# A change to a kernel

A Trainium2 kernel in raw Bass. Each change is traced through the code before it is run; then its result is given, and at the end why.

## The inputs

From the reference program:

~~~python
D_MODEL = 1024
BATCH = 1
SEQ = 512
DEPTH = 2
N_EVEN = (DEPTH + 1) // 2
N_ODD = DEPTH // 2
GLA_HEADS = 4
GLA_DK = 64
GLA_DV = 128
GLA_GATE_RANK = 16
GLA_GATE_TAU = 16.0
GLA_CHUNK = 64
DSA_HEADS = 4
DSA_HEAD_DIM = 128
IDX_HEADS = 8
IDX_DIM = 64
DSA_TOPK = 256
POOL_WINDOWS = (2, 4, 8, 16)
POOL_GROUPS = 4
POOL_CH = 128
SB_HEADS = 4
SB_HEAD_DIM = 128
BLOCK_Q = 128
ROPE_THETA = 10000.0
NORM_EPS = 1e-6
D_FF = ((8 * D_MODEL + 3 * 256 - 1) // (3 * 256)) * 256
AB_SPLITS = (GLA_HEADS * GLA_DK, GLA_HEADS * GLA_DK, GLA_HEADS * GLA_DV, GLA_GATE_RANK,
             GLA_HEADS * GLA_DV,
             DSA_HEADS * DSA_HEAD_DIM, DSA_HEADS * DSA_HEAD_DIM, DSA_HEADS * DSA_HEAD_DIM,
             IDX_HEADS * IDX_DIM, IDX_DIM, IDX_HEADS)
AB_IN = sum(AB_SPLITS)
D_MIX_AB = GLA_HEADS * GLA_DV + DSA_HEADS * DSA_HEAD_DIM
CD_SPLITS = (POOL_GROUPS * POOL_CH, SB_HEADS * SB_HEAD_DIM, SB_HEADS * SB_HEAD_DIM,
             SB_HEADS * SB_HEAD_DIM)
def setup_inputs(seed=0):
    out = dict(first_inputs(seed))
    for name, value in second_inputs(seed + 1).items():
        if name != "x":
            out[name + "_2"] = value
    for name, value in third_inputs(seed + 2).items():
        if name != "x":
            out[name + "_3"] = value
    return out
def setup_inputs(seed=0):
    import zlib
    import numpy as np
    out = dict(_drawn_inputs(seed))
    spreads = {}
    factors = {'gla_gate_b': 8.0,
     'dsa_q_norm': 3.217,
     'dsa_k_norm': 3.867,
     'ctx_3': 8.0,
     'c_ctx_3': 8.0,
     'b_mod_3': 8.0,
     'g_pre_mix_3': 7.602,
     'g_post_mix_3': 7.729,
     'g_pre_mlp_3': 7.663,
     'g_post_mlp_3': 8.0,
     'ret_decay_logit_3': 8.0,
     'sgu_w_s_3': 3.231,
     'sgu_b_s_3': 8.0,
     'sgu_norm_3': 8.0,
     'w_branch_a_3': 3.412,
     'w_branch_b_3': 3.709}
    for name, (base, spread) in spreads.items():
        noise = np.random.default_rng([zlib.crc32(name.encode()), seed]).standard_normal(out[name].shape)
        drawn = base * np.exp(spread * noise) if base else spread * noise
        out[name] = __import__('jax').numpy.asarray(drawn.astype(out[name].dtype))
    for name, factor in factors.items():
        out[name] = (out[name] * factor).astype(out[name].dtype)
    return out
~~~

## The kernel

This version passes the check below. Parts that the changes do not touch are left out, as marked.

~~~python
from contextlib import ExitStack, contextmanager
import numpy as np
import concourse.bass as bass
from concourse import mybir
F32 = mybir.dt.float32
F32R = mybir.dt.float32r
I32 = mybir.dt.int32
ALU = mybir.AluOpType
ACT = mybir.ActivationFunctionType
AX = mybir.AxisListType
P = 128
S = 512
D = 1024
KD = D // P
NB = S // P
# ... lines 16 to 19 left out
EPS = 1e-6
# ... lines 21 to 31 left out
FIRST_ROWS = (0, 2, 4, 6, 8, 14, 16, 18, 20, 22, 24, 26, 28, 34, 36, 38)
CHUNK = 64
NCH = S // CHUNK
CONV = 31
def square_constants():
# ... lines 37 to 39 left out
    cb, sb = np.zeros((P, P)), np.zeros((P, P))
    for g in range(2):
        s = slice(64 * g, 64 * g + 64)
        cb[s, s] = np.cos(a64)
        sb[s, s] = -np.sin(a64)
    norm = 1.0 / np.sqrt(S * 64.0)
    out = {
# ... lines 47 to 57 left out
        "dft_sin": sb * norm,
    }
    return {k: np.asarray(v, np.float32) for k, v in out.items()}
SQUARES = list(square_constants())
def other_constants():
    p = np.arange(P)
    inv = lambda half: (10000.0 ** (-np.arange(half) / half)).astype(np.float32)
    sel = np.zeros((P, 4, P))
    for h in range(4):
        sel[h::32, h] = 1
    t = np.arange(16)
    return {
        "reset": np.tile((np.arange(S) % CHUNK != 0).astype(np.float32), (P, 1)),
        "count": np.tile(np.stack([1.0 / np.minimum(t + 1, 2 ** (g + 1)) for g in range(4)]).reshape(1, 64), (P, 1)),
        "sel": sel.reshape(P, 4 * P),
        "freq_q": inv(64)[p % 64][:, None],
        "freq_i": inv(32)[p % 32][:, None],
        "sign_q": np.where(p < 64, 1.0, -1.0)[:, None],
        "sign_i": np.where(p % 64 < 32, -1.0, 1.0)[:, None],
        "eps": np.full((P, 1), EPS),
        "eps_squared": np.full((P, 1), EPS * EPS),
        "one": np.ones((P, 1)),
        "pick": np.tile(np.eye(4).reshape(1, 16), (P, 1)),
        "pick_wide": np.tile(np.eye(4, 32).reshape(1, 128), (P, 1)),
    }
SELF_W, CTX_W = 896, 640
def late_constants():
    p = np.arange(P)[:, None]
    x = np.arange(SELF_W)[None, :]
    d = x - 384 - p
    y = np.arange(CTX_W)[None, :]
    rows = np.repeat(np.arange(S // 64, dtype=np.float32), 64)
    cols = np.tile(np.arange(64, dtype=np.float32), S // 64)
    freqs = (np.float32(10000.0) ** (-np.arange(32, dtype=np.float32) / 32)).astype(np.float32)
    ang = np.concatenate([rows[:, None] * freqs, cols[:, None] * freqs], axis=-1).astype(np.float64).T
# ... lines 93 to 105 left out
VECTORS = [
    ("mix_norm", 2 * D), ("ffn_norm", 2 * D), ("ada_b", 2 * 6 * D), ("gla_gate_b", 256), ("gla_out_norm", P),
    ("dsa_q_norm", P), ("dsa_k_norm", P), ("pool_scale", 4 * P), ("sb_q_norm", P), ("sb_k_norm", P),
    ("norm_mix_2", 2 * D), ("norm_ffn_2", 2 * D), ("norm_final_2", D), ("m_conv_w_2", 4 * D), ("m_conv_b_2", D),
    ("m_head_norm_2", D), ("c_b_in_2", 2 * D), ("c_dw_w_2", CONV * D), ("c_dw_b_2", D), ("c_ln_g_2", D),
    ("c_ln_b_2", D), ("c_b_out_2", D), ("f_conv_w_2", 2 * 3 * 2 * FF), ("f_conv_b_2", 2 * 2 * FF),
    ("b_mod_3", 6 * D), ("g_pre_mix_3", D), ("g_post_mix_3", D), ("g_pre_mlp_3", D), ("g_post_mlp_3", D),
]
VCOL = {}
NV = 0
for _name, _n in VECTORS:
    VCOL[_name] = NV
    NV += _n // P
# ... lines 119 to 142 left out
    name, kind, tiles, kt = stage
# ... lines 144 to 150 left out
    for name, kind, tiles, _ in STAGES:
# ... lines 152 to 157 left out
def mixing_keys():
    k = [("ss", 0), ("bc", 0)]
# ... lines 160 to 170 left out
    k += [("ss", 1), ("bc", 1), ("ss", 2), ("bc", 2)]
    k += [("stat_s", t) for t in range(8)] + [("z", 0, j) for j in range(NB)]
    for slot in range(SB_SLOTS):
        k += [("z", SB_SCORES[slot], j) for j in range(NB)] if slot in SB_SCORES else []
        k += [("cum", SB_SUMS[slot], j) for j in range(NB)] if slot in SB_SUMS else []
        k += [("sb", SB_VALUES[slot])] if slot in SB_VALUES else []
        k += [("pool", g) for g in SB_POOLS.get(slot, ())]
    k += [("sb", 3)]
    k += [("ss", 3), ("bc", 3), ("ss", 4), ("bc", 4)]
# ... lines 180 to 188 left out
    k += [("ss", 5), ("bc", 5), ("ss", 6), ("bc", 6), ("ssc", 0), *(("dw", t) for t in range(KD)), ("lnm", 0), ("lnv", 0), ("ss", 7), ("bc", 7)]
    k += [("ss", 8), ("ss", 9), ("bc", 9), ("bc", 8)]
# ... lines 191 to 231 left out
    def bank(self, key):
        return self.banks[:, self.number[key] % RING, :]
# ... lines 234 to 238 left out
    def emptied(self, key):
        n = self.number[key]
        return self.empty_sem[n % RING], n // RING + 1
class Chip:
    def __init__(self, nc, ctx, dram):
        self.dram = dram
        def sb(name, shape, dt=F32):
            return ctx.enter_context(nc.sbuf_tensor(name, shape, dt))
        def sem(name):
            return ctx.enter_context(nc.semaphore(name))
        self.x = sb("x_tiles", [P, KD * S])
        self.w = sb("weight_ring", [P, RING * SLOT])
        self.w_hi = sb("weight_hi", [P, SPLIT_RING * SLOT], F32R)
        self.w_lo = sb("weight_lo", [P, SPLIT_RING * SLOT], F32R)
        with ExitStack() as rows:
# ... lines 254 to 259 stand in the diff
        with ExitStack() as rounded:
            self.h_r = rounded.enter_context(nc.sbuf_tensor("h_rounded", [P, KD * S], F32R))
            self.relu_r = rounded.enter_context(nc.sbuf_tensor("relu_hi", [P, (F3T - 4) * S], F32R))
            with ExitStack() as raw:
                self.relu_raw = raw.enter_context(nc.sbuf_tensor("relu_raw", [P, (POOL - F3T + 4) * S], F32))
            self.rest_r = rounded.enter_context(nc.sbuf_tensor("relu_lo", [P, (POOL - F3T + 4) * S], F32R))
        with ExitStack() as mlstm:
            mlstm.enter_context(nc.sbuf_tensor("below_m_lo", [P, (KD + 36) * S], F32))
            self.m_lo = mlstm.enter_context(nc.sbuf_tensor("m_lo", [P, KD * S], F32R))
        self.h_lo = sb("h_lo", [P, KD * S], F32R)
        self.mid_hi = sb("mid_hi", [P, FT * S], F32R)
# ... lines 271 to 287 stand in the diff
        banks = [ctx.enter_context(nc.psum_tensor(n, [P, RING, S], F32)) for n in ("proj_banks", "mix_banks")]
        self.proj = Ring(banks[0], sem("proj_full"), [sem(f"proj_empty{i}") for i in range(RING)], projection_keys())
        self.mix = Ring(banks[1], sem("mix_full"), [sem(f"mix_empty{i}") for i in range(RING)], mixing_keys())
        self.landed = [sem(f"w_landed{i}") for i in range(RING)]
        self.first_rows = [sem(f"first_row{i}") for i in range(len(FIRST_ROWS))]
        self.ada_landed = [sem(f"ada_landed{i}") for i in range(ADA_RING)]
        self.sem = {n: sem(n) for n in (
            "x_loaded", "c_loaded", "constants", "squares_in", "setup", "late", "pool_loaded", "dft_loaded", "cond_loaded", "ctx_loaded", "late_tables", "act_chain", "dve_chain",
            "sq_summed", "rstd_ready", "cond_ready", "pos_ready", "trig_ready", "ada_used", "ada_copied", "ada_first", "mod_ready", "sq_ready", "xn_ready", "h_ready",
# ... lines 297 to 301 left out
            "x_ready", "r_normed", "ctx_sq", "ctx_scaled", "hc_ready", "final_sq", "final_summed", "final_sum", "vs_var", "vs_std", "vs_ready", "lg_abs", "lg_ready", "table_arg", "table_ready",
# ... lines 303 to 312 left out
        self.third = {self.first_split[SPLIT_UP[r]] + 2: at for r, at in THIRD.items()}
    def T(self, i, n=1):
        return self.pool[:, i * S:(i + n) * S]
# ... lines 316 to 319 left out
    def ada_slot(self, row):
        q = row % ADA_RING
        if q < ADA_RING - 1:
            return self.ada[:, q * D:(q + 1) * D]
        return self.cond[:, D:2 * D] if row < 80 else self.T(56, 2)
    def ada_has_landed(self, row):
        return self.ada_landed[row % ADA_RING], 16 * (row // ADA_RING + 1)
    def last_mid(self, n, raw=None, rows=None):
        raw, rows = raw or self.relu_raw, rows or self.ada
        return raw[:, (28 + n) * S:(29 + n) * S] if n < 2 else rows[:, (2 + n) * S:(3 + n) * S]
# ... lines 330 to 360 left out
    def q_scale(self, h):
        return self.small[:, 192 + NB * h:192 + NB * (h + 1)]
    def k_scale(self, h):
        return self.small[:, 176 + NB * h:176 + NB * (h + 1)]
# ... lines 365 to 380 left out
    def gain_row(self, n, p):
        return self.ada[:, 2 * D + p * S:2 * D + (p + 1) * S] if n == 0 else self.sq_const[:, 2 * P + p * S:2 * P + (p + 1) * S]
# ... lines 383 to 392 left out
    def held(self, name, n):
        if name == "ro" and n >= 5:
            return tuple(self.relu_r[:, at * S:(at + 2) * S] for at in (4 * (n - 5), 4 * (n - 5) + 2))
        if name == "dnr" and n == F3T - 1:
            return tuple(self.h_r[:, at * S:(at + 2) * S] for at in (4, 6))
# ... lines 398 to 400 left out
    def first_up(self, t):
        return tuple(self.rest_r[:, (at - F3T + 4) * S:(at + 2 - F3T + 4) * S] for at in (43 + 4 * t, 45 + 4 * t))
# ... lines 403 to 422 left out
    def hi(self, n):
        if n in self.third:
            at = self.third[n][0]
            return self.mid_hi[:, at * S:(at + 2) * S]
        return self.w_hi[:, (n % SPLIT_RING) * SLOT:(n % SPLIT_RING + 1) * SLOT]
    def lo(self, n):
        if n in self.third:
            at = self.third[n][1]
# ... lines 431 to 435 left out
    def const(self, name):
        at = 0
        for k, v in other_constants().items():
            if k == name:
                return self.other[:, at:at + v.shape[1]]
            at += v.shape[1]
        raise KeyError(name)
    def v(self, name, k=0, n=1):
        return self.vec[:, VCOL[name] + k:VCOL[name] + k + n]
    def m(self, layer, part, k=0, n=1):
        at = 48 * layer + 8 * part + k
        return self.mod[:, at:at + n]
    def g(self, use, k=0, n=1):
# ... lines 449 to 460 left out
    def link(self, ins):
        self.done(ins, self.chain)
    def done(self, ins, sem):
        ins.then_inc(sem, 1)
        self.eng.wait_ge(sem, self.next(sem))
# ... lines 466 to 472 left out
PLAIN = {4: ("norm_mix_2", 0), 5: ("norm_ffn_2", 0), 6: ("norm_mix_2", 8), 7: ("norm_ffn_2", 8)}
PLAIN_SPLIT = (4, 5, 7)
SQ0, RSTD = 44, 54
# ... lines 476 to 479 left out
def sync_program(nc, sp, c):
# ... lines 481 to 489 left out
    for stage in STAGES:
        name, kind, tiles, kt = stage
        first, total = c.first_chunk[name], chunks_of(stage)
# ... lines 493 to 502 left out
        for n in range(RING if looped else total):
# ... lines 504 to 506 left out
            if first + n == 1:
                sp.dma_start(c.sq_const[:, :], d["squares"]).then_inc(s["squares_in"], 16)
# ... lines 509 to 528 left out
    _, kind, tiles, kt = STAGE[name]
# ... lines 530 to 536 left out
def gpsimd_program(nc, pool, c):
    d, s = c.dram, c.sem
    row = lambda ap: ap.partition_broadcast(P)
    pool.dma_start(c.cond[:, 0:D], row(d["c"])).then_inc(s["c_loaded"], 16)
# ... lines 541 to 568 left out
    pool.dma_start(c.cond[:, 0:D], row(d["c_3"])).then_inc(s["cond_loaded"], 16)
    pool.dma_start(c.cond[:, D:2 * D], row(d["c_ctx_3"])).then_inc(s["cond_loaded"], 16)
# ... lines 571 to 580 left out
    pool.wait_ge(*c.mix.filled(("ss", 9)))
# ... lines 582 to 591 left out
    pool.dma_start(c.sgu_b, row(d["sgu_b"])).then_inc(s["dft_loaded"], 16)
def tensor_program(nc, pe, c):
    s, proj, mix, T, H, X = c.sem, c.proj, c.mix, c.T, c.H, c.X
    mm = nc.tensor.matmul
    def open_bank(ring, key):
        pe.wait_ge(*ring.may_fill(key))
        return ring.bank(key)
    def feature_tile(name, t, rhs, n=S, ready=None):
        bank = open_bank(proj, (name, t))
        per = pieces(STAGE[name][3])
# ... lines 602 to 642 left out
    def part_step(name, t, k, hi, lo, first=0):
        n, w = c.first_split[name] + t, slice(k * P, (k + 1) * P)
        bank = open_bank(proj, (name, t)) if k == first else proj.bank((name, t))
        if k == first:
            pe.wait_ge(s["w_split"], n + 1)
        for m, (stationary, moving) in enumerate(((c.hi, hi), (c.hi, lo), (c.lo, hi))):
# ... lines 649 to 651 left out
    def pair_step(name, k, hi, lo, first=0):
        for t in range(2):
            part_step(name, t, k, hi, lo, first)
    def split_loop(name, hi, lo, ready, norm=None, started=False):
        _, _, tiles, kt = STAGE[name]
        per = pieces(kt)
        use0, split0 = proj.number[(name, 0)], c.first_split[name]
        def four_tiles(i, first=0):
            home = split0 + (4 * len(per) if first == 0 else 0)
            for j in range(first, 4):
# ... lines 662 to 664 left out
                for q, size in enumerate(per):
                    n = j * len(per) + q
                    pe.wait_ge(s["w_split"], i * (4 * len(per)) + (split0 + n + 1))
                    for b in range(size):
                        if j == 0 and ready is not None and ready(k) is not None:
                            pe.wait_ge(*ready(k))
                        w = slice(b * P, (b + 1) * P)
# ... lines 672 to 685 left out
    def split_feature_tile(name, t, hi, lo):
        bank, n = open_bank(proj, (name, t)), c.first_split[name] + t
        pe.wait_ge(s["w_split"], n + 1)
        for k in range(KD):
            w = slice(k * P, (k + 1) * P)
# ... lines 691 to 726 left out
        bank = open_bank(mix, key) if first == 0 else mix.bank(key)
# ... lines 728 to 732 left out
    def hold_clock(bank, count):
        for _ in range(count):
            mm(bank, c.square("ones"), c.sq_const[:, 0:S], start=True, stop=True)
    def keep_clock(bank):
        for _ in range(3):
# ... lines 738 to 745 stand in the diff
                row_sums(r, T(SQ0 + k), k == 0, k == KD - 1)
# ... lines 747 to 752 stand in the diff
            keep_clock(open_bank(mix, ("bc", r)))
# ... lines 754 to 769 stand in the diff
    def h_tok(k, t):
        return c.h[:, k * S + t * P:k * S + (t + 1) * P]
    pe.wait_ge(s["constants"], 16 * 2)
    norm(0)
    pe.wait_ge(s["squares_in"], 16)
    for t in range(5):
        feature_tile(*(("iq", t) if t < 4 else ("ik", 0)), H, ready=h_ready(0))
        if t == 4:
            pe.wait_ge(s["setup"], 16 * 4)
            for n in range(NB):
                bank = open_bank(proj, ("iw", n))
                for k in range(KD):
                    last = mm(bank[:, 0:8], h_tok(k, n), c.wsmall[:, 32 * k + 16:32 * k + 24], start=k == 0, stop=k == 7)
                last.then_inc(proj.full_sem, 1)
            bank = open_bank(proj, ("glow", 0))
            for k in range(KD):
                last = mm(bank[0:16, :], c.wsmall[:, 32 * k:32 * k + 16], H(k), start=k == 0, stop=k == 7)
# ... lines 787 to 808 left out
    for t in range(2):
        mm(open_bank(mix, ("gate", t)), c.gate_up[0:16, t * P:(t + 1) * P], T(53)[0:16, :], start=True, stop=True) \
# ... lines 811 to 818 left out
        bank = open_bank(mix, ("kdt", t))
# ... lines 820 to 822 left out
    def gla_scores(h):
        bank, r = open_bank(mix, ("att", h)), 64 * (h % 2)
        for n in range(NB):
            w = slice(n * P, (n + 1) * P)
# ... lines 827 to 830 left out
        bank = open_bank(mix, ("kv", t, e))
# ... lines 832 to 837 left out
    def gla_values(h):
# ... lines 839 to 841 left out
        bank = open_bank(mix, ("o", h))
        for n in range(NB):
            w = slice(n * P, (n + 1) * P)
            mm(bank[:, w], T(30 + n)[:, h * P:(h + 1) * P], T(ATT[h])[:, w], start=n == 0, stop=False, skip_group_check=True)
            for ch in (2 * n, 2 * n + 1):
                if ch > 0:
                    w = slice(ch * CHUNK, (ch + 1) * CHUNK)
                    last = mm(bank[:, w], T(5 + 2 * t, 2)[r:r + 64, ch * P:(ch + 1) * P], T(26 + t)[r:r + 64, w],
                              start=False, stop=ch == NCH - 1, skip_group_check=True)
        last.then_inc(mix.full_sem, 1)
    def gate_half(t, half):
        bank = proj.bank(("gr", t)) if half else open_bank(proj, ("gr", t))
# ... lines 854 to 859 left out
    def gla_step(key):
# ... lines 861 to 869 left out
        if kind == "stat_o":
            bank = open_bank(mix, ("stat_o", 0))
            for h in range(4):
                pe.wait_ge(*mix.emptied(("o", h)))
                for j in range(NB):
                    last = mm(bank[32 * h:32 * h + 32, 0:P], c.const("pick_wide")[:, 32 * j:32 * j + 32], T(ATT[h])[:, j * P:(j + 1) * P],
                              start=j == 0, stop=j == NB - 1)
            last.then_inc(mix.full_sem, 1)
        if kind == "bc_o":
            bank, r = open_bank(mix, ("bc_o", t)), slice(32 * t, 32 * t + 4)
            pe.wait_ge(s["gla_var"], 1)
            for j in range(NB):
                last = mm(bank[:, j * P:(j + 1) * P], c.const("sel")[r, j * P:(j + 1) * P], T(52)[r, P:2 * P], start=True, stop=True)
# ... lines 883 to 885 left out
    for t in range(9):
        if t < 8:
            feature_tile(*dsa_key(t), H)
        if 1 <= t <= 8:
            pe.wait_ge(*proj.emptied(dsa_key(t - 1)))
            bank, squares = open_bank(mix, ("stat_d", t - 1)), T(48 + (t - 1) % 2)
# ... lines 892 to 902 left out
    def out_step(k, tiles=(0, 1)):
# ... lines 904 to 974 left out
        bank = open_bank(mix, ("sb", h))
# ... lines 976 to 995 left out
    for t in range(1, 9):
# ... lines 997 to 999 left out
        bank, squares = open_bank(mix, ("stat_s", t - 1)), T(20 + (t - 1) % 2)
        if t <= 4:
            mm(bank, c.square("ones"), squares, start=True, stop=True).then_inc(mix.full_sem, 1)
# ... lines 1003 to 1012 left out
    for k in (0, 1, 4, 5):
        pe.wait_ge(*mix.emptied(("pool", k) if k < 4 else ("sb", k - 4)))
# ... lines 1015 to 1018 left out
    for t in range(2):
        for k in (3, 6, 7):
            if t == 0:
                pe.wait_ge(*mix.emptied(("pool", k) if k < 4 else ("sb", k - 4)))
# ... lines 1023 to 1031 left out
        bank = open_bank(proj, key)
# ... lines 1033 to 1037 left out
    bank = open_bank(mix, ("acol", 0))
    for j in range(NB):
        last = nc.tensor.transpose(bank[:, 4 * j:4 * j + 4], T(29)[0:4, j * P:(j + 1) * P], c.square("ident")[0:4, 0:4])
# ... lines 1041 to 1044 left out
        for n, row in enumerate((T(31), T(28))):
# ... lines 1046 to 1051 left out
    def values(h):
        p = c.m_score(h)
        for n in range(3):
            bank = open_bank(mix, ("mn", h, n) if n < 2 else ("md", h))
            for j in range(NB):
                if n == 0:
                    pe.wait_ge(*mix.emptied(("ms", h, j)))
                if n == 0 and j == 0:
                    pe.wait_ge(*proj.emptied(("mv", NB * (h // 2) + NB - 1)))
                v = T(8 + 2 * j, 2)[:, (2 * h + n) * P:(2 * h + n + 1) * P] if n < 2 else c.square("ones")
                last = mm(bank[:, P * j:S], v, p[:, TRI[j]:TRI[j + 1]], start=j == 0, stop=j == NB - 1, skip_group_check=True)
            last.then_inc(mix.full_sem, 1)
# ... lines 1064 to 1101 left out
        bank = open_bank(mix, ("dw", t - 1))
# ... lines 1103 to 1116 left out
    def final_norms(q):
# ... lines 1118 to 1122 left out
        if q == 1:
            for n, (r, at) in enumerate(((9, 3), (8, 1))):
                pe.wait_ge(s["rstd_ready"], 8 + n + 1)
# ... lines 1126 to 1175 left out
        bank = open_bank(mix, ("grow", n))
# ... lines 1177 to 1187 left out
        bank = open_bank(mix, ("four", t))
# ... lines 1189 to 1193 left out
        bank = open_bank(mix, ("sgu", t))
# ... lines 1195 to 1201 left out
    with pe.Fori(0, 4) as i:
        for j in range(12):
# ... lines 1204 to 1207 left out
            at, count = ((0, KD), (0, KD), (0, KD), (0, 4), (4, 2), (6, 2))[g]
# ... lines 1209 to 1218 left out
        chunks, first = STAGE[name][3] // 2, c.first_split[name]
# ... lines 1220 to 1247 left out
    def half_turned(half):
        pe.wait_ge(s["h10_diag"], 2 * half + 2)
        for b in range(4):
            bank = open_bank(mix, ("ht", half, b))
            for k in range(2 * b, 2 * b + 2):
                for t in range(2 * half, 2 * half + 2):
                    at = k % 2 * 256 + t % 2 * P
                    last = mm(bank[:, at:at + P], X(k)[:, t * P:(t + 1) * P], c.token_scale(t), start=True, stop=True)
            last.then_inc(mix.full_sem, 1)
    def half_pair(half):
        cols = slice(256 * half, 256 * (half + 1))
        for k in range(KD):
            pe.wait_ge(s["h10_hi"], KD * half + k + 1)
            w = slice(k * P, (k + 1) * P)
            for t in range(2):
# ... lines 1263 to 1265 left out
                for n, part in enumerate(c.first_up(t)):
                    mm(bank[:, cols], part[:, w], hi10(k)[:, cols], start=k + n == 0, stop=False, skip_group_check=True)
    def half_rest(half):
        cols = slice(256 * half, 256 * (half + 1))
        for n, k in enumerate(REST_ORDER):
            pe.wait_ge(s["h10_lo"], KD * half + n + 1)
            for t in range(2):
                last = mm(proj.bank(("upr", t))[:, cols], c.first_up(t)[0][:, k * P:(k + 1) * P], c.H_lo(k)[:, cols], start=False,
                          stop=n == KD - 1, skip_group_check=True)
# ... lines 1275 to 1289 left out
def scalar_program(nc, act, c):
    s, proj, mix, T, H, X = c.sem, c.proj, c.mix, c.T, c.H, c.X
    st = Steps(act, s["act_chain"])
    def f(out, in_, func, **kw):
        return nc.scalar.activation(out, in_, func, **kw)
    def copy_out(ring, key, dst, func=ACT.Copy, rows=P, n=S, **kw):
        act.wait_ge(*ring.filled(key))
        st.last(f(dst, ring.bank(key)[0:rows, 0:n], func, **kw), ring.emptied(key))
    eps = c.const("eps")
    def root(key, dst, count, n=S):
        copy_out(mix, key, dst, ACT.Sqrt, n=n, scale=1.0 / count, bias=eps)
# ... lines 1301 to 1310 left out
    def st_round(ins, chunks=1):
# ... lines 1312 to 1323 left out
    def round_down(layer):
        for n in range(SPLIT_RING, 3 * KD):
# ... lines 1326 to 1332 left out
            if layer == 3 and n >= 3 * KD - KD:
                k = n - 3 * KD + KD
                act.wait_ge(s["ctx_scaled"], k + 1)
                st.done(f(c.ctx(k), c.ctx(k), ACT.Identity, scale=c.g(6, k), bias=c.m(3, 0, k)), s["hc_ready"])
# ... lines 1337 to 1348 left out
    def set_table(func):
        st.link(f(c.small[:, 160:161], eps, func))
    def square(r, k):
# ... lines 1352 to 1358 left out
        if r == 8:
            st.done(f(H(k), X(k), ACT.Square, scale=c.v("norm_final_2", k)), s["final_sq"])
    def prepare(r):
        set_table(ACT.Sqrt)
        if r in SPLIT_UP:
            round_chunk(SPLIT_UP[r], 0)
    def norm(r):
        if r not in NORM_AFTER:
            for k in range(KD):
                if k == KD - 1:
# ... lines 1369 to 1375 stand in the diff
        if r in MODULATED:
            shift_and_round(r)
        elif r in SPLIT_NORMS:
            for k in range(KD):
# ... lines 1380 to 1388 stand in the diff
        act.wait_ge(s["mod_ready"], ready)
        for k in range(KD):
            act.wait_ge(s["xn_ready"], 8 * list(MODULATED).index(r) + k + 1)
            if r in SPLIT_NORMS:
                st.done(f(c.norm_hi(r, k), H(k), ACT.Identity, bias=c.m(layer, part, k)), s["h_rounded"])
            else:
                f(H(k), H(k), ACT.Identity, bias=c.m(layer, part, k)).then_inc(s["h_ready"], 1)
    def head_stat(ring, key, raw, sq, scale=1.0):
        act.wait_ge(*ring.filled(key))
        f(raw, ring.bank(key), ACT.Copy, scale=scale)
# ... lines 1399 to 1402 left out
    st.done(f(c.cond[:, 0:D], c.cond[:, 0:D], ACT.Silu), s["cond_ready"])
# ... lines 1404 to 1419 left out
    for n in range(NB):
        copy_out(proj, ("iw", n), c.small[:, 8 + 8 * n:16 + 8 * n], n=8, scale=(8 ** -0.5) * (64 ** -0.5))
    copy_out(proj, ("glow", 0), T(53)[0:16, :], rows=16)
# ... lines 1423 to 1431 left out
    for t in range(2):
        act.wait_ge(*mix.filled(("gate", t)))
        f(T(54 + t), mix.bank(("gate", t)), ACT.Identity, bias=c.v("gla_gate_b", t))
        st.last(f(T(56 + t), mix.bank(("gate", t)), ACT.Abs, bias=c.v("gla_gate_b", t)), mix.emptied(("gate", t)))
    st.link(f(T(56, 2), T(56, 2), ACT.Exp, scale=-1.0))
    st.done(f(T(56, 2), T(56, 2), ACT.Ln, bias=c.const("one")), s["gate_ready"])
    for t in range(4):
        copy_out(proj, ("gv", t), T(30 + t))
    for t in range(2):
        copy_out(proj, ("gq", t), T(26 + t), scale=64 ** -0.5)
# ... lines 1442 to 1445 left out
    for t in range(2):
        act.wait_ge(s["span_ready"], t + 1)
        f(T(E_GLA[t][0]), T(12 + t), ACT.Exp, scale=1 / 16)
        f(T(E_GLA[t][1]), T(12 + t), ACT.Exp, scale=-1 / 16)
        f(T(E_GLA[t][2]), T(54 + t), ACT.Exp, scale=1 / 16)
        f(T(E_GLA[t][3]), T(56 + t), ACT.Exp, scale=1 / 16)
        last = T(56 + t).rearrange("p (n c) -> p n c", c=CHUNK)[:, :, CHUNK - 1:CHUNK]
        st.done(f(c.small[:, 40 + 8 * t:48 + 8 * t].unsqueeze(2), last, ACT.Exp, scale=1 / 16), s["decay_ready"])
    for t in range(9):
# ... lines 1455 to 1458 left out
        elif t < 8:
            head_stat(proj, dsa_key(t), T(dsa_home(t)), T(48 + t % 2), scale=c.v("dsa_q_norm"))
# ... lines 1461 to 1469 left out
    def gla_evict(key):
# ... lines 1471 to 1473 left out
        if kind == "stat_o":
            copy_out(mix, ("stat_o", 0), T(52)[:, 0:P], ACT.Sqrt, n=P, scale=1.0 / P, bias=eps)
# ... lines 1476 to 1478 left out
    for n in range(len(units) + 2):
        if n < 16:
# ... lines 1481 to 1483 left out
            st.done(f(z, z, ACT.Exp, scale=c.q_scale(h)[:, b:b + 1], bias=c.small[:, 56 + n % 2:57 + n % 2],
                      accum_out=c.small[:, 58 + n % 2:59 + n % 2]), s["p_ready"])
# ... lines 1486 to 1507 left out
        def four(i, first=0):
# ... lines 1509 to 1516 left out
        four(0, first=1)
# ... lines 1518 to 1542 left out
    def softplus_parts(h):
        z, l = T(28 + 3 * (h % 2), 3), T(34 + 3 * (h % 2), 3)
        act.wait_ge(s["k_scaled"], h + 1)
        for j in range(NB):
            act.wait_ge(*mix.filled(("z", h, j)))
            bank = mix.bank(("z", h, j))[:, 0:S - P * j]
            scale = c.k_scale(h)[:, j:j + 1]
# ... lines 1550 to 1552 left out
        st.link(f(l, l, ACT.Exp, scale=-1.0))
        st.done(f(l, l, ACT.Ln, bias=c.const("one")), s["z_ready"])
# ... lines 1555 to 1557 left out
    def stick_hi(h):
        act.wait_ge(*mix.filled(("sb", h)))
        f(c.cdo_hi(4 + h), mix.bank(("sb", h)), ACT.Copy).then_inc(s["sb_hi"], 1)
    softplus_parts(0)
    for slot in range(SB_SLOTS):
# ... lines 1563 to 1575 left out
        for g in SB_POOLS.get(slot, ()):
            act.wait_ge(*mix.filled(("pool", g)))
            f(c.cdo_hi(g), mix.bank(("pool", g)), ACT.Copy, scale=c.v("pool_scale", g)).then_inc(s["pool_hi"], 1)
# ... lines 1579 to 1648 left out
    def conv_ffn(layer):
# ... lines 1650 to 1653 left out
        def four(i, first=0):
            for p in range(2):
                for g in range(2):
# ... lines 1657 to 1663 left out
                    f(T(52 + 2 * p + g), proj.banks[:, u % RING, :], ACT.Identity,
                      scale=c.vec[:, bass.ds(i * 2 + (w0 + col), 1)], bias=c.vec[:, bass.ds(i * 2 + (b0 + col), 1)]) \
# ... lines 1666 to 1669 left out
        four(0, first=1)
# ... lines 1671 to 1724 left out
        for n, (at, width) in enumerate(TABLES):
# ... lines 1726 to 1769 left out
    def gate_tiles(i, last=False):
# ... lines 1771 to 1787 left out
    gate_tiles(3, last=True)
# ... lines 1789 to 1792 left out
        st.link(f(c.y_bias(0, NB), c.y_stat(0, 0, NB), ACT.Identity, scale=1.0 / D, bias=eps))
    def root_token(stage, t, out):
        square_token(stage, 1, t, out)
        st.done(f(c.y_scale(t), c.y_stat(1, t), ACT.Sqrt, scale=1.0 / D, bias=c.y_bias(t)), s["y_root"])
# ... lines 1797 to 1800 left out
        st.done(f(c.x_scale(t), c.x_stat(0, t), ACT.Sqrt, scale=1.0 / D, bias=eps), s["h10_root"])
# ... lines 1802 to 1805 left out
    def round_half(half):
        use, layer, part, ready = MODULATED[10]
# ... lines 1808 to 1810 left out
        for k in range(KD):
# ... lines 1812 to 1814 left out
            f(c.norm_hi(10, k)[:, cols], bank, ACT.Identity, scale=c.g(use, k), bias=c.m(layer, part, k)).then_inc(s["h10_hi"], 1)
    def raw_half(half):
        use, layer, part, _ = MODULATED[10]
# ... lines 1818 to 1827 left out
    set_table(ACT.Sqrt)
# ... lines 1829 to 1850 left out
    def relu_tiles(i, last=False):
# ... lines 1852 to 1876 left out
    per = pieces(STAGE[name][3])
    return per[n % len(per)] * P
def split_use(c, split):
    name = [x for x in SPLIT if c.first_split[x] <= split][-1]
    n, per = split - c.first_split[name], len(pieces(STAGE[name][3]))
# ... lines 1882 to 1885 left out
    earlier = sum({FT: 2 * KD, F3T: 3 * KD}.get(STAGE[x][3], {"sv": 3, "mv": 6, "rv": 3, "fv": 3, "ro": 4}.get(x, 0)) for x in SPLIT[:SPLIT.index(name)])
# ... lines 1887 to 1894 left out
PE_TAPS = [7] * (KD - 1) + [17]
TAPS_BEFORE = [sum(PE_TAPS[:t]) for t in range(KD + 1)]
PAD = S + CONV - 1
def diagonal(c, t, n):
    at = (TAPS_BEFORE[t] + n) * P
    return c.T(19, 17)[:, at:at + P]
# ... lines 1901 to 1903 left out
def vector_program(nc, dve, c):
    s, proj, mix, T, H, X, small = c.sem, c.proj, c.mix, c.T, c.H, c.X, c.small
    st = Steps(dve, s["dve_chain"])
    v = nc.vector
    def tt(out, a, b, op):
        return v.tensor_tensor(out, a, b, op)
    def ts(out, a, x, op0, y=None, op1=None):
        if op1 is None:
            return v.tensor_scalar(out, a, x, None, op0)
        return v.tensor_scalar(out, a, x, y, op0, op1)
    def stt(out, a, x, b, op0, op1):
        return v.scalar_tensor_tensor(out=out, in0=a, scalar=x, in1=b, op0=op0, op1=op1)
    def ada_row(row, cond, column):
        dve.wait_ge(*c.ada_has_landed(row))
        w = c.ada_slot(row)
        v.tensor_tensor_reduce(w, w, cond, 1.0, 0.0, ALU.mult, ALU.add, column).then_inc(s["ada_used"], 1)
        dve.wait_ge(s["ada_used"], row + 1)
    def ada_rows(first, n):
        for row in range(first, first + n):
            j = row + len(FIRST_ROWS)
            ada_row(row, c.cond[:, 0:D], c.mod[:, j:j + 1])
    def add_bias(layer, first, n, bias, at):
        cols = c.mod[:, 48 * layer + first:48 * layer + first + n]
        st.link(tt(cols, cols, c.v(bias, at + first, n), ALU.add))
    def gains(use, layer, part, w, at):
        st.done(stt(c.g(use, 0, 8), c.m(layer, part, 0, 8), 1.0, c.v(w, at, 8), ALU.add, ALU.mult), s["mod_ready"])
    def inverse(key, rt):
        dve.wait_ge(*mix.emptied(key))
        st.link(v.reciprocal(rt, rt))
    def sum_up(r, k):
        total = T(SQ0)
        dve.wait_ge(s["sq_ready"], 8 * stat_count(r) + k + 1)
        st.done(tt(total, total, T(SQ0 + k), ALU.add), s["sq_summed"])
        if r == 8:
            dve.wait_ge(s["final_sq"], k + 1)
# ... lines 1939 to 1945 stand in the diff
                sum_up(r, k)
        if r in SPLIT_UP:
            rest_chunk(SPLIT_UP[r], 0)
        if r > 0:
            inverse_root(r)
        if r in SPLIT_UP:
            rest_chunk(SPLIT_UP[r], 1)
        scale_tiles(r)
    def scale_tiles(r):
        dve.wait_ge(*mix.filled(("bc", r)))
        rstd = mix.bank(("bc", r))
        for k in range(KD):
            if r in MODULATED:
                st.done(stt(H(k), X(k), c.g(MODULATED[r][0], k), rstd, ALU.mult, ALU.mult), s["xn_ready"])
            else:
                name, at = PLAIN[r]
                ins = stt(H(k), X(k), c.v(name, at + k), rstd, ALU.mult, ALU.mult)
# ... lines 1963 to 1999 left out
    def residual(stage, gate=None, bias=None, after=None):
        r = [r for r in NORM_AFTER if NORM_AFTER[r] == stage][0]
        for k in range(KD):
# ... lines 2003 to 2013 left out
            elif bias is not None:
                ins = stt(X(k), proj.bank(key), bias(k), X(k), ALU.add, ALU.add)
# ... lines 2016 to 2022 left out
    def rotation_table(n):
        name, phase, out = ("i", "i", "q", "q")[n], (np.pi / 2, 0.0)[n % 2], T(TRIG[n])
        if n % 2 == 0:
            st.link(ts(T(41), T(40), c.const("freq_" + name), ALU.mult))
        st.link(ts(T(42), T(41), 1 / (2 * np.pi), ALU.mult, phase / (2 * np.pi), ALU.add))
        st.link(ts(T(42), T(42), ROUND, ALU.add, ROUND, ALU.subtract))
# ... lines 2029 to 2031 left out
        if phase:
            st.link(ts(out, out, phase, ALU.add))
        st.done(ts(out, out, 3.1415925, ALU.min, -3.1415925, ALU.max), s["pos_ready"])
    dve.wait_ge(s["cond_ready"], 1)
    for r, at in enumerate(FIRST_ROWS):
# ... lines 2037 to 2039 left out
        st.link(v.tensor_tensor_reduce(T(at, 2), T(at, 2), c.cond[:, 0:D], 1.0, 0.0, ALU.mult, ALU.add, c.mod[:, r:r + 1]))
# ... lines 2041 to 2049 left out
    st.link(ts(T(13), T(13), c.const("sign_i"), ALU.mult))
# ... lines 2051 to 2155 left out
    for n in range(len(units) + 1):
# ... lines 2157 to 2164 left out
        if n < 16:
# ... lines 2166 to 2170 left out
            sel = c.square("causal_neg") if b == 0 else T(16 + b)[:, 0:width]
# ... lines 2172 to 2204 left out
    def ada_in_loop(i, q, layer, ctx):
        row = 48 * layer + q - len(FIRST_ROWS)
# ... lines 2207 to 2213 left out
        v.tensor_tensor_reduce(w, w, c.cond[:, 0:D], 1.0, 0.0, ALU.mult, ALU.add, c.acc[:, q:q + 1]).then_inc(s["ada_used"], 1)
        dve.wait_ge(s["ada_used"], i * 4 + row + 1)
    def ada_columns(i, layer, ctx):
        done = 11 * (layer - 1)
        for n in range(2 if ctx else 1):
            to = 48 * layer if n == 0 else 3 * 48
            v.tensor_copy(c.mod[:, bass.ds(i * 4 + to, 4)], c.acc[:, 4 * n:4 * n + 4]).then_inc(s["ada_copied"], 1)
# ... lines 2221 to 2224 left out
        def four(i, first=0):
# ... lines 2226 to 2238 left out
        four(0, first=1)
        with dve.Fori(1, 2 * FT // 4) as i:
            four(i)
    def last_row(layer, ctx, j):
        row = 48 * layer + j - len(FIRST_ROWS)
        if ctx:
            dve.wait_ge(*c.ada_has_landed(row))
# ... lines 2246 to 2346 left out
        bank = proj.bank(("mqk", t))
# ... lines 2348 to 2430 left out
    def conv_ffn(ffn):
# ... lines 2432 to 2434 left out
        def four(i, first=0):
            for p in range(2):
                for g in range(2):
# ... lines 2438 to 2441 left out
                    for back in (1, 2):
                        col = w0 + 2 * FT * (2 - back) + FT * g + p
                        ins = stt(a[:, back:S], proj.banks[:, u % RING, 0:S - back], c.vec[:, bass.ds(i * 2 + col, 1)],
# ... lines 2445 to 2456 left out
        four(0, first=1)
# ... lines 2458 to 2471 left out
    for t in range(KD):
# ... lines 2473 to 2475 left out
        acc, own = T(11 + t), CONV - PE_TAPS[t]
        st.link(ts(acc, u[:, 0:S], c.v("c_dw_w_2", t), ALU.mult, c.v("c_dw_b_2", t), ALU.add))
        for k in range(1, own - (t < KD - 1)):
            if (t, k) == (KD - 2, 19):
                gated(KD - 1)
            st.link(stt(acc, u[:, k:k + S], c.v("c_dw_w_2", 8 * k + t), acc, ALU.mult, ALU.add))
        dve.wait_ge(*mix.filled(("dw", t)))
        if t == KD - 1:
            st.link(tt(acc, acc, mix.bank(("dw", t)), ALU.add))
# ... lines 2485 to 2487 left out
        st.last(tt(acc, acc, mix.bank(("dw", t)), ALU.add), mix.emptied(("dw", t)))
        k = own - 1
        st.done(stt(acc, u[:, k:k + S], c.v("c_dw_w_2", 8 * k + t), acc, ALU.mult, ALU.add), s["u_ready"])
# ... lines 2491 to 2493 left out
    st.last(ts(T(RSTD), mix.bank(("lnm", 0)), 1 / D, ALU.mult), mix.emptied(("lnm", 0)))
    for k in range(KD):
        st.done(tt(T(11 + k), T(11 + k), T(RSTD), ALU.subtract), s["u_centred"])
    inverse(("lnv", 0), T(RSTD))
    for k in range(KD + 1):
        if k < KD:
            st.done(tt(T(11 + k), T(11 + k), T(RSTD), ALU.mult), s["u_normed"])
# ... lines 2501 to 2503 left out
    residual("cout", bias=lambda k: c.v("c_b_out_2", k))
# ... lines 2505 to 2514 left out
    def log_decays():
        e, l, y, t8 = small[:, 80:88], small[:, 88:96], small[:, 128:136], small[:, 136:144]
        dve.wait_ge(s["lg_abs"], 1)
        st.link(ts(y, e, 1.0, ALU.add))
        st.link(ts(t8, y, -1.0, ALU.add))
        st.link(tt(t8, e, t8, ALU.subtract))
        st.link(v.reciprocal(y, y))
        st.link(tt(t8, t8, y, ALU.mult))
        st.link(tt(l, l, t8, ALU.add))
# ... lines 2524 to 2538 stand in the diff
            st.done(stt(X(k), X(k), c.v("norm_final_2", k), mix.bank(("bc", 8)), ALU.mult, ALU.mult), s["x_ready"])
        dve.sem_inc(*mix_release(mix, ("bc", 8)))
    final_norms()
    def rest_r(n):
        rest_chunk(*R_CHUNKS[n])
    for n in range(SPLIT_RING):
# ... lines 2545 to 2551 left out
    own, before, after = (T(at, 2)[:, 0:width] for at, width in TABLES)
    def table_args(h):
        fwd, bwd = small[:, 88 + h:89 + h], small[:, 92 + h:93 + h]
        st.link(ts(own, dist[:, 0:SELF_W], fwd, ALU.mult))
        st.done(stt(own, dist[:, SELF_W:2 * SELF_W], bwd, own, ALU.mult, ALU.add), s["table_arg"])
        st.done(ts(before, dist[:, 2 * SELF_W:2 * SELF_W + CTX_W], fwd, ALU.mult), s["table_arg"])
        st.done(ts(after, dist[:, 2 * SELF_W + CTX_W:6 * S], bwd, ALU.mult), s["table_arg"])
# ... lines 2559 to 2562 left out
    for unit in range(10):
# ... lines 2564 to 2579 left out
        if unit == 5:
# ... lines 2581 to 2583 left out
            st.done(v.tensor_reduce(small[:, 96:112], squared.rearrange("p (g c) -> p g c", c=64), AX.X, ALU.add), s["vs_var"])
        if unit == 7:
            dve.wait_ge(s["vs_std"], 1)
            st.link(v.reciprocal(small[:, 96:112], small[:, 96:112]))
            st.link(tt(vs, vs, small[:, 96:112].unsqueeze(2).broadcast_to([P, 16, 64]), ALU.mult))
            dve.wait_ge(s["late"], 16 * 2)
            vb = T(33, 2).rearrange("p (n c) -> p n c", c=256)
            st.done(tt(vb, vb, c.sgu_norm[:, :].unsqueeze(1).broadcast_to([P, NB, 256]), ALU.mult), s["vs_ready"])
# ... lines 2592 to 2595 left out
    for t in range(2):
        key = ("sgu", t)
        dve.wait_ge(*mix.filled(key))
        for g in range(2):
            r = slice(64 * g, 64 * g + 64)
            bias = c.sgu_b[r, (2 * t + g) * P:(2 * t + g + 1) * P].unsqueeze(1).broadcast_to([64, NB, P])
            out = c.late_tile(4 + t)[r, :].rearrange("p (n c) -> p n c", c=P)
            ins = tt(out, mix.bank(key)[r, :].rearrange("p (n c) -> p n c", c=P), bias, ALU.add)
# ... lines 2604 to 2621 left out
    def branch_tiles(i, last=False):
# ... lines 2623 to 2644 left out
    branch_tiles(3, last=True)
# ... lines 2646 to 2649 left out
    def gained(stage, p, t, out, row, done):
        dve.wait_ge(s["y_sq"], done + NB * p + t + 1)
        st.last(tt(out, proj.bank((stage, NB * p + t)), row, ALU.mult), proj.emptied((stage, NB * p + t)))
# ... lines 2653 to 2664 left out
        use, layer, part, _ = MODULATED[10]
# ... lines 2666 to 2700 left out
    def square_tiles(i, last=False):
        for j in range(4):
# ... lines 2703 to 2711 left out
            at = i * (4 * S)
# ... lines 2713 to 2770 left out
def rows(w):
# ... lines 2772 to 2777 left out
def lay_out(a):
# ... lines 2779 to 2781 left out
    row = lambda w, lo, hi: rows(np.ascontiguousarray(w[:, lo:hi]))
# ... lines 2783 to 2804 left out
    small = np.concatenate([ab[:, 1024:1040], ab[:, 3664:3672], mw[:, 3072:3080]], 1)
# ... lines 2806 to 2833 left out
~~~

## The check

Each version is built for the chip and then run in the instruction-level simulator with its race detector on. The run must end, and the outputs must be finite and agree with the reference within bounds. A version can fail by a data race, a semaphore race, a deadlock, NaN or inf, wrong values, a read of memory that it has not written, or a refusal by the build. The simulator fills memory that was never written with NaN and refuses most reads of bytes that still belong to an earlier tile.

## Change 1, to the kernel above

~~~diff
--- before.py
+++ after.py
@@ -254,6 +254,17 @@
             self.ada = rows.enter_context(nc.sbuf_tensor("ada_ring", [P, (ADA_RING - 1) * D], F32))
             self.cond = rows.enter_context(nc.sbuf_tensor("cond", [P, 2 * D], F32))
         self.late_r = sb("late_rounded", [P, (ADA_RING + 1) * D], F32R)
+        self.sq_const = sb("squares", [P, len(SQUARES) * P])
+        self.other = sb("others", [P, sum(v.shape[1] for v in other_constants().values())])
+        self.vec = sb("vectors", [P, NV])
+        self.wsmall = sb("small_weights", [P, KD * 32])
+        self.gate_up = sb("gate_up", [16, 256])
+        self.sgu_norm = sb("sgu_norm", [P, 256])
+        self.m_bias = sb("m_bias", [4, 2])
+        self.mod = sb("mod", [P, 4 * 48])
+        self.gain = sb("gain", [P, 9 * 8])
+        self.acc = sb("ada_acc", [P, 8])
+        self.small = sb("small", [P, 208])
         with ExitStack() as mixing:
             self.h = mixing.enter_context(nc.sbuf_tensor("h_tiles", [P, KD * S], F32))
             self.pool = mixing.enter_context(nc.sbuf_tensor("scratch", [P, POOL * S], F32))
@@ -271,17 +282,6 @@
         self.mid_lo = sb("mid_lo", [P, FT * S], F32R)
         self.h_hi = sb("h_hi", [P, KD * S], F32R)
         self.unsplit = sb("unsplit", [P, (POOL - 2 * FT - KD) * S])
-        self.sq_const = sb("squares", [P, len(SQUARES) * P])
-        self.other = sb("others", [P, sum(v.shape[1] for v in other_constants().values())])
-        self.vec = sb("vectors", [P, NV])
-        self.wsmall = sb("small_weights", [P, KD * 32])
-        self.gate_up = sb("gate_up", [16, 256])
-        self.sgu_norm = sb("sgu_norm", [P, 256])
-        self.m_bias = sb("m_bias", [4, 2])
-        self.mod = sb("mod", [P, 4 * 48])
-        self.gain = sb("gain", [P, 9 * 8])
-        self.acc = sb("ada_acc", [P, 8])
-        self.small = sb("small", [P, 208])
         self.pool_w = self.T(55)
         self.sgu_w = self.cond[:, 3 * S:4 * S]
         self.sgu_b = self.cond[:, 2 * S:3 * S]
@@ -738,8 +738,6 @@
             mm(bank[:, 0:2 * P], c.square("ones"), c.sq_const[:, 0:2 * P], start=True, stop=True)
     def norm(r):
         n = stat_count(r)
-        if r > 0:
-            keep_clock(open_bank(mix, ("ss", r)))
         if r == 0:
             for k in range(KD):
                 pe.wait_ge(s["sq_ready"], k + 1)
@@ -747,6 +745,7 @@
         else:
             pe.wait_ge(s["sq_summed"], 6 * n)
             row_sums(r, T(SQ0), True, False)
+            keep_clock(mix.bank(("ss", r))[:, 2 * P:4 * P])
             pe.wait_ge(s["sq_ready"], 8 * (n + 1))
             row_sums(r, T(SQ0 + KD - 1), False, True)
         if r > 0:
@@ -754,16 +753,17 @@
         pe.wait_ge(s["rstd_ready"], r + 1)
         spread_rows(r, 1)
     def row_sums(r, squares, first, last):
-        bank = (open_bank(mix, ("ss", r)) if first else mix.bank(("ss", r)))[0:4, 0:P]
+        bank = open_bank(mix, ("ss", r)) if first else mix.bank(("ss", r))
         for j in range(NB):
-            ins = mm(bank, c.const("pick")[:, 4 * j:4 * j + 4], squares[:, j * P:(j + 1) * P], start=first and j == 0,
-                     stop=last and j == NB - 1)
+            ins = mm(bank[32 * j:32 * j + 32, 0:P], c.const("pick_wide")[:, 32 * j:32 * j + 32], squares[:, j * P:(j + 1) * P], start=first, stop=last,
+                     skip_group_check=True)
         if last:
             ins.then_inc(mix.full_sem, 1)
     def spread_rows(r, at):
         bank = open_bank(mix, ("bc", r))
         for j in range(NB):
-            last = mm(bank[:, j * P:(j + 1) * P], c.const("sel")[0:4, j * P:(j + 1) * P], T(RSTD)[0:4, at * P:(at + 1) * P], start=True, stop=True)
+            rows = slice(32 * j, 32 * j + 32)
+            last = mm(bank[:, j * P:(j + 1) * P], c.const("sel")[rows, j * P:(j + 1) * P], T(RSTD)[rows, at * P:(at + 1) * P], start=True, stop=True)
         last.then_inc(mix.full_sem, 1)
     def h_ready(r):
         return lambda k: (s["h_ready"], h_count(r, k))
@@ -1369,7 +1369,7 @@
                     prepare(r)
                 square(r, k)
         act.wait_ge(*mix.filled(("ss", r)))
-        ins = f(T(RSTD)[0:4, 0:P], mix.bank(("ss", r))[0:4, 0:P], ACT.Sqrt, scale=1.0 / D, bias=eps[0:4, :])
+        ins = f(T(RSTD)[:, 0:P], mix.bank(("ss", r))[:, 0:P], ACT.Sqrt, scale=1.0 / D, bias=eps)
         ins.then_inc(mix.emptied(("ss", r))[0], 1)
         if r in SPLIT_UP:
             round_chunk(SPLIT_UP[r], 1)
@@ -1380,9 +1380,9 @@
                 round_h(r, k)
     def final_norms():
         act.wait_ge(s["final_sum"], 1)
-        both = T(RSTD)[0:4, 2 * P:3 * P]
-        f(both, both, ACT.Sqrt, scale=1.0 / D, bias=c.const("eps_squared")[0:4, :]).then_inc(s["final_sum"], 1)
-        f(T(RSTD)[0:4, 0:P], mix.bank(("ss", 8))[0:4, 0:P], ACT.Sqrt, scale=1.0 / D, bias=eps[0:4, :]).then_inc(mix.emptied(("ss", 8))[0], 1)
+        both = T(RSTD)[:, 2 * P:3 * P]
+        f(both, both, ACT.Sqrt, scale=1.0 / D, bias=c.const("eps_squared")).then_inc(s["final_sum"], 1)
+        f(T(RSTD)[:, 0:P], mix.bank(("ss", 8))[:, 0:P], ACT.Sqrt, scale=1.0 / D, bias=eps).then_inc(mix.emptied(("ss", 8))[0], 1)
         shift_and_round(9)
     def shift_and_round(r):
         use, layer, part, ready = MODULATED[r]
@@ -1939,7 +1939,7 @@
             st.done(tt(H(0), H(0), H(k), ALU.add), s["final_summed"])
     def inverse_root(r):
         dve.wait_ge(*mix.emptied(("ss", r)))
-        st.done(v.reciprocal(T(RSTD)[0:4, P:2 * P], T(RSTD)[0:4, 0:P]), s["rstd_ready"])
+        st.done(v.reciprocal(T(RSTD)[:, P:2 * P], T(RSTD)[:, 0:P]), s["rstd_ready"])
     def norm(r):
         if r not in NORM_AFTER and r > 0:
             for k in range(1, KD - 1):
@@ -2524,15 +2524,15 @@
         st.link(stt(l, small[:, 0:8], 0.0, l, ALU.min, ALU.subtract))
     residual("dn3", after=scale_ctx)
     def final_norms():
-        both = T(RSTD)[0:4, 2 * P:3 * P]
+        both = T(RSTD)[:, 2 * P:3 * P]
         dve.wait_ge(*mix.filled(("ss", 9)))
-        st.link(ts(both, mix.bank(("ss", 8))[0:4, 0:P], EPS, ALU.mult))
-        tt(both, both, mix.bank(("ss", 9))[0:4, 0:P], ALU.add).then_inc(s["final_sum"], 1)
+        st.link(ts(both, mix.bank(("ss", 8))[:, 0:P], EPS, ALU.mult))
+        tt(both, both, mix.bank(("ss", 9))[:, 0:P], ALU.add).then_inc(s["final_sum"], 1)
         dve.wait_ge(s["final_sum"], 2)
         dve.sem_inc(*mix_release(mix, ("ss", 9)))
-        st.done(v.reciprocal(T(RSTD)[0:4, 3 * P:4 * P], both), s["rstd_ready"])
+        st.done(v.reciprocal(T(RSTD)[:, 3 * P:4 * P], both), s["rstd_ready"])
         dve.wait_ge(*mix.emptied(("ss", 8)))
-        st.done(v.reciprocal(T(RSTD)[0:4, P:2 * P], T(RSTD)[0:4, 0:P]), s["rstd_ready"])
+        st.done(v.reciprocal(T(RSTD)[:, P:2 * P], T(RSTD)[:, 0:P]), s["rstd_ready"])
         scale_tiles(9)
         dve.wait_ge(*mix.filled(("bc", 8)))
         for k in range(KD):
~~~

### Trace

**1. The hunks, in order.**
- `Chip.__init__`: eleven tensors, `squares` to `small`, move from after `unsplit` to just after `late_r`. Sizes are unchanged.
- PE `norm(r)`: for r > 0, `keep_clock(open_bank(mix, ("ss", r)))` is removed. `keep_clock(mix.bank(("ss", r))[:, 2 * P:4 * P])` now stands between the two `row_sums` calls.
- `row_sums`: the output changes from `[0:4, 0:P]` to four quadrants `[32j:32j+32, 0:P]`, with `pick_wide` and `start=first` on every j.
- `spread_rows`: the operands change from partitions 0:4 to 32j..32j+31.
- Scalar `norm` and `final_norms`: 4 rows become 128.
- Vector `inverse_root` and `final_norms`: 4 rows become 128.

**2. Does moving the tensors break an overlay?** `mixing`, `rounded`, `raw` and `mlstm` are scoped allocations, each released before the next view of the region. The permanent views after them are `h_lo` (KD), `mid_hi` (FT), `mid_lo` (FT), `h_hi` (KD) and `unsplit` (POOL − 2FT − KD). They sum to KD + POOL tiles, exactly `h` plus `pool`. With the constants allocated below that region, every overlay moves up by the same amount. `late_r` still directly follows the release of `ada` and `cond`, with (ADA_RING + 1)·D elements against (ADA_RING − 1)·D + 2·D. The total is the same, and the names exist before any program uses them.

**3. Does the one-hot arithmetic agree?** `np.eye(4, 32)` flattened has a 1 at 32j + j. The slice `[:, 32j:32j+32]` therefore sends the column sum to row j of quadrant j, which is partition 33j: 0, 33, 66, 99. The other 31 rows of each quadrant get 0. `sel[h::32, h] = 1` makes block j of `sel` equal 1 where p % 32 == j. Inside rows 32j..32j+31 that is partition 33j again. For j = 0, 1 and 3 the pairs are 0/0, 33/33 and 99/99.

**4. Can the zero rows give inf or NaN?** For an ordinary norm they become sqrt(0 + 1e-6) = 1e-3, with reciprocal 1000. For norm 9 they become 0·EPS + 0, then sqrt(1e-12) = 1e-6, with reciprocal 1e6. Both are finite and meet a 0 in `sel`. Every partition 0..127 of the ss bank's columns 0:P is written by the quadrant matmuls, so the wider Scalar and Vector reads meet written bytes.

**5. Are the new operand shapes legal?** `row_sums` has K = 128 and M = 32 with outputs at partitions 0, 32, 64 and 96, which are legal column tiles. `stat_o` has the same form. `spread_rows` has K = 32 at starts 0, 32, 64 and 96, while `bc_o` already reads rows from 32t. `eps`, `eps_squared` and `one` are [P, 1], so the full-height bias fits. Each new Vector op takes at most one PSUM tensor: `ts(both, bank 8)`, then `tt(both, both, bank 9)`.

**6. Is the ss bank opened before its first write?** The removed line carried `pe.wait_ge(*ring.may_fill(key))`. `row_sums(r, T(SQ0), True, False)` calls `open_bank` because `first` is true, so the wait survives ahead of the moved `keep_clock`. For r = 0, k = 0 opens it.

**7. Do the four quadrant groups disturb each other?** With `first` true, each j issues `start=True` on its own quadrant. The clear covers the bank × the quadrants written, so j = 1 clears only partitions 32..63 and leaves j = 0 alone. In norm 0, k = 0 starts all four groups, k = 1..6 accumulate, and k = 7 accumulates and increments `full_sem` on j = 3. The sum over eight tiles is right.

**8. What does the moved `keep_clock` do for r > 0?** The order on PE is:
- `row_sums(r, T(SQ0), True, False)` writes columns 0:128 of all four quadrants. T(SQ0) holds tiles 0..6, added by the Vector `sum_up` for k = 1..6.
- `keep_clock` runs three times `mm(bank[:, 0:2 * P], ..., start=True, stop=True)`. Here `bank` is the slice starting at 2P, so it writes columns 256:512 on all 128 partitions.
- `row_sums(r, T(SQ0 + 7), False, True)` writes columns 0:128 with `start=False`.

The data columns are disjoint, but are the written bits? The Trainium skill's PSUM page says that a matmul with `first_mm` clears the bits of the whole 2 KiB bank in every quadrant it writes, whichever bytes it touches. The bank is 512 fp32 = 2048 bytes, so columns 0:128 lie in the cleared region. Their data stays but their bits go to 0. The last `row_sums` therefore overwrites the partial sum.

**9. What follows in numbers?** Row 33j ends with the squares of feature tile 7 only, 128 features out of 1024. Tiles 0..6 are lost. Scalar still applies `scale=1.0 / D`, so for features of similar size the mean square is about one eighth and the reciprocal root about 2.8 times too large. `scale_tiles` multiplies that into every H(k). Per-token ratios differ too, so this is no uniform factor. The values remain positive and finite because of eps. Nothing in printed `norm(r)` replays the lost add. In the removed order the clock matmuls came before the first start, where clearing was harmless.

**10. The other `keep_clock`.** For ("bc", r) it writes columns 0:256 before `spread_rows`, whose four matmuls all use `start=True` and cover 0:512. Its leftovers are overwritten and nothing accumulates.

**11. Do the four matmuls of `spread_rows` collide?** Each contracts over a different 32-row group and writes all quadrants of one bank, at columns 128j. The skill's PSUM page says that TensorE writes from different row tiles into one bank × quadrant can collide, with an error on the chip. Previously all four used rows 0:4. This occurs already in norm 0. Whether the simulator's detector models concurrency inside the PE queue is not shown; if it orders matmuls by that queue, the numbers come out right. This is a real hazard with uncertain detection.

**12. Could the moved clock matmul be refused?** Whether skipped groups are still tracked is not visible. Callers for norms 8 and 9 are partly left out.

**13. Weighing.** The layout, selectors and waits hold. The cleared bits in step 8 act on every schedule for each norm(r) with r > 0. The row-tile overlap comes earlier but depends on the detector. The forecast is wrong finite values, with a bank conflict as the main alternative.

Verdict before the run: it gives wrong values (chance of passing: 4 in 100).

### Result

The version failed with a data race.

~~~text
PsumBankConflict: PSUM bank conflict (core 0): PE WRITE(mix_banks) and the earlier PE WRITE(mix_banks) both use PSUM bank 5, partitions 0-31, and nothing orders them: the earlier instruction is PE instruction #33 and engine PE is only synchronized with PE instructions through #32. PSUM collision: two Tensor Engine matmuls from different row tiles (stationary operands at SBUF partitions 0 and 32, tiling mode 32x128) write the same PSUM bank quadrant (partitions 0-127 and 0-127) without ordering. The PE array runs different row tiles of one tiling mode concurrently; on trn2 this is NRT error 1004 (PSUM_COLLISION) at 4 or more fp32 columns per matmul and silently wrong sums at 1-2 columns.
Prior Instruction I-1642 :  PE Matmult wait:S[mix_empty1]>=0 out=[dt.float32@mix_banks_set+512:[[2048, 128], [1, 128]]] in=[dt.float32@scratch_set+27776:[[29696, 32], [1, 128]], dt.float32@others_set+576:[[1239, 32], [1, 128]]] start_tensor_calc=True stop_tensor_calc=True tile_size=(32, 128) tile_position=(0, 0) 
Current Instruction I-1643 :  PE Matmult out=[dt.float32@mix_banks_set+640:[[2048, 128], [1, 128]]] in=[dt.float32@scratch_set+978048:[[29696, 32], [1, 128]], dt.float32@others_set+40352:[[1239, 32], [1, 128]]] start_tensor_calc=True stop_tensor_calc=True tile_size=(32, 128) tile_position=(32, 0) 
~~~

## Trying a fix

Step 11 found it: PE #33 and I-1643 are the j = 0 and j = 1 matmuls of `spread_rows`, row tiles 0 and 32, both in bank 5. The repair needs one row tile with foreign rows zeroed. Step 8's cleared bits need the clock matmuls in another bank.

~~~diff
--- before.py
+++ after.py
@@ -80,4 +80,5 @@
         "pick": np.tile(np.eye(4).reshape(1, 16), (P, 1)),
         "pick_wide": np.tile(np.eye(4, 32).reshape(1, 128), (P, 1)),
+        "own_row": (p % 33 == 0)[:, None] * (p < 100)[:, None] * np.ones((P, 1)),
     }
 SELF_W, CTX_W = 896, 640
@@ -746,5 +747,5 @@
             pe.wait_ge(s["sq_summed"], 6 * n)
             row_sums(r, T(SQ0), True, False)
-            keep_clock(mix.bank(("ss", r))[:, 2 * P:4 * P])
+            keep_clock(open_bank(mix, ("bc", r)))
             pe.wait_ge(s["sq_ready"], 8 * (n + 1))
             row_sums(r, T(SQ0 + KD - 1), False, True)
@@ -763,6 +764,5 @@
         bank = open_bank(mix, ("bc", r))
         for j in range(NB):
-            rows = slice(32 * j, 32 * j + 32)
-            last = mm(bank[:, j * P:(j + 1) * P], c.const("sel")[rows, j * P:(j + 1) * P], T(RSTD)[rows, at * P:(at + 1) * P], start=True, stop=True)
+            last = mm(bank[:, j * P:(j + 1) * P], c.const("sel")[:, j * P:(j + 1) * P], T(RSTD)[:, at * P:(at + 1) * P], start=True, stop=True)
         last.then_inc(mix.full_sem, 1)
     def h_ready(r):
@@ -1938,7 +1938,10 @@
             dve.wait_ge(s["final_sq"], k + 1)
             st.done(tt(H(0), H(0), H(k), ALU.add), s["final_summed"])
+    def invert_rows(out, roots):
+        st.link(v.reciprocal(out, roots))
+        st.done(ts(out, out, c.const("own_row"), ALU.mult), s["rstd_ready"])
     def inverse_root(r):
         dve.wait_ge(*mix.emptied(("ss", r)))
-        st.done(v.reciprocal(T(RSTD)[:, P:2 * P], T(RSTD)[:, 0:P]), s["rstd_ready"])
+        invert_rows(T(RSTD)[:, P:2 * P], T(RSTD)[:, 0:P])
     def norm(r):
         if r not in NORM_AFTER and r > 0:
@@ -2531,7 +2534,7 @@
         dve.wait_ge(s["final_sum"], 2)
         dve.sem_inc(*mix_release(mix, ("ss", 9)))
-        st.done(v.reciprocal(T(RSTD)[:, 3 * P:4 * P], both), s["rstd_ready"])
+        invert_rows(T(RSTD)[:, 3 * P:4 * P], both)
         dve.wait_ge(*mix.emptied(("ss", 8)))
-        st.done(v.reciprocal(T(RSTD)[:, P:2 * P], T(RSTD)[:, 0:P]), s["rstd_ready"])
+        invert_rows(T(RSTD)[:, P:2 * P], T(RSTD)[:, 0:P])
         scale_tiles(9)
         dve.wait_ge(*mix.filled(("bc", 8)))
~~~

All four spread matmuls now contract 128 rows in one row tile. The mask leaves only partitions 0, 33, 66 and 99, so block j of `sel` picks row 33j. The clock matmuls clear only the bc bank, which `spread_rows` rewrites. Risks are one more constant column (1239 to 1240), an earlier wait on the bc bank, extra Vector chain counts and left-out users of the RSTD tile's other rows. A pass is likelier than not. Chance of passing: 72 in 100.

The patched version passed the check.

The run confirms one row tile with masked rows, and passes with the clock matmuls in the bc bank; neither hunk was tested alone, and the patched version was not run on a chip. It cures both faults. It gives up the 32-row operands of `spread_rows` and adds a masking Vector op per inversion. "need the clock matmuls in another bank" is too strong: before the first `row_sums`, the ss bank serves too. "The repair needs one row tile with foreign rows zeroed" is too strong as well: a wait on each matmul's completion before the next row tile's matmul would order them, and a full-height selector with its only 1 at row 33j would need no mask, since the other rows are finite.

## Why change 1 failed

The deciding rule is on the Trainium skill's PSUM page: different row tiles must not write one bank × quadrant at once, and software has to order them. Disjoint columns do not help. Before the change every j read rows 0:4, one row tile. A chip would be harmed: each matmul writes 128 columns, and the page gives error 1004 at 4 or more.

The trace in hindsight. Step 11 found the pair and the rule, but then said "if it orders matmuls by that queue, the numbers come out right" and called detection uncertain. Step 13 put the fault second, and its "waits hold" is false for `spread_rows`, which has no wait between its row tiles. The check names a race detector, and the Trainium skill's PSUM page leaves synchronization between row tiles writing one bank to software, with error 1004 measured without it. `spread_rows(r, 1)` in norm 0 also runs before any r > 0 norm. Those printed facts ranked the row-tile race first. Step 5's precedent `bc_o` settles operand legality only: there `r` is fixed by t, so all four matmuls of a bank share one row tile.

The second fault, steps 8 and 9, is sound by the same page. No run showed it, since the race stopped the first run. The patched version does not have it: its `keep_clock` between the two `row_sums` calls writes the bc bank, whose data `spread_rows` rewrites.

To carry over. When a change puts matmuls of one tiling mode that share a PSUM bank × quadrant in different row tiles (in 32-row mode, K of 32 or less starting at partition 0, 32, 64 or 96; 64-row tiles likewise), treat them as concurrent and look for a wait or an explicit drain between them. Disjoint columns and PE queue order do not close it.
